# A change to a kernel

A Trainium2 kernel in raw Bass. Each change is traced through the code before it is run; then its result is given, and at the end why.

## The inputs

From the reference program:

~~~python
D_MODEL = 1024
BATCH = 1
SEQ = 1024
DEPTH = 1
DEC_BATCH = 1
DEC_SEQ = 64
PAST_LEN = 512
CHUNK = 64
D_MIX = D_MODEL
D_SSM = D_MIX // 2
D_CONV = D_MIX - D_SSM
SSM_GROUP = 16
N_SSM_GROUPS = D_SSM // SSM_GROUP
SSM_STATE = 64
CONV_WIDTH = 3
CONV_HEADS = 8
D_PROJ = D_SSM + 3 * D_CONV
N_EXPERTS = 64
TOP_K = 6
N_EXPERT_GROUPS = 8
TOPK_GROUPS = 4
D_EXPERT = 256
D_SHARED = D_EXPERT
ROUTED_SCALE = 2.5
MOE_BLOCK = 128
DEEPNORM_ALPHA = (2.0 * DEPTH) ** 0.25
DEEPNORM_BETA = (8.0 * DEPTH) ** -0.25
LN_EPS = 1e-5
RMS_EPS = 1e-6
kernel_name = 'hybrid_s5_shortconv_moe_stream'
~~~

The reference program's inputs, by name, type and shape:

~~~text
x_prompt: float32 [1, 1024, 1024]
x_sample: float32 [1, 64, 1024]
state_ssm_re: float32 [1, 1, 32, 64]
state_ssm_im: float32 [1, 1, 32, 64]
cache_conv: float32 [1, 1, 2, 512]
ln_in_g: float32 [1024]
ln_in_b: float32 [1024]
w_in: float32 [1, 1024, 2048]
lam_re: float32 [1, 32, 64]
lam_im: float32 [1, 32, 64]
log_dt: float32 [1, 32]
ssm_b_re: float32 [1, 32, 64, 16]
ssm_b_im: float32 [1, 32, 64, 16]
ssm_c_re: float32 [1, 32, 16, 64]
ssm_c_im: float32 [1, 32, 16, 64]
ssm_d: float32 [1, 512]
w_glu: float32 [1, 512, 512]
b_glu: float32 [1, 512]
conv_w: float32 [1, 3, 512]
beta_ssm: float32 [1, 512]
beta_conv: float32 [1, 512]
w_out: float32 [1, 1024, 1024]
ln1_g: float32 [1, 1024]
ln1_b: float32 [1, 1024]
w_router: float32 [1, 1024, 64]
router_bias: float32 [1, 64]
w_gate: float32 [1, 64, 1024, 256]
w_up: float32 [1, 64, 1024, 256]
w_down: float32 [1, 64, 256, 1024]
ws_gate: float32 [1, 1024, 256]
ws_up: float32 [1, 1024, 256]
ws_down: float32 [1, 256, 1024]
ln2_g: float32 [1, 1024]
ln2_b: float32 [1, 1024]
~~~

## The kernel

This version passes the check below. Parts that the changes do not touch are left out, as marked.

~~~python
from contextlib import ExitStack
import numpy as np
import concourse.bass as bass
from concourse import mybir
ALU = mybir.AluOpType
ACT = mybir.ActivationFunctionType
F32 = mybir.dt.float32
F32R = mybir.dt.float32r
I32 = mybir.dt.int32
BF16 = mybir.dt.bfloat16
P = 128
D = 1024
KD = D // P
N_PROMPT = 1024
N_SAMPLE = 64
N_TOK = N_PROMPT + N_SAMPLE
N_TILES = (N_TOK + P - 1) // P
LAST_ROWS = N_TOK - (N_TILES - 1) * P
ROWS = N_TILES * P
D_HALF = 512
KH = D_HALF // P
GROUPS = 32
GC = 16
STATE = 64
GT = P // GC
T = 8
NK = N_TOK // T
NKP = N_PROMPT // T
# ... lines 29 to 36 left out
TOK_CHUNKS = [(0, CW), (CW, CW), (2 * CW, N_TOK - 2 * CW)]
# ... lines 38 to 74 left out
def trunk_stage(nc, io, keep, co):
    with ExitStack() as ctx:
# ... lines 77 to 87 left out
        crow = m.sb("crow", [P, KH, P])
        crow_sw = m.sb("crow_sw", [P, KH, P])
# ... lines 90 to 107 left out
        def dup(dst, src, order):
            return [(dst[:, 64 * h:64 * h + 64], src[w]) for h, w in enumerate(order)]
        @block.sync
        def _(sp):
# ... lines 112 to 114 left out
            for k, (src, order) in enumerate((
                    (lr, (0, 1)), (li, (0, 1)), (h0, (0, 1)), (h0, (1, 0)))):
                slot = (0, 1, 3, 4)[k]
                for dst, s in dup(rows[:, slot, :], src, order):
                    sp.dma_start(dst, s).then_inc(s_par, 16)
            with nc.allow_non_contiguous_dma(reason="a column of step sizes"):
# ... lines 121 to 130 left out
        def _(act):
# ... lines 132 to 135 left out
            c_re = io.ssm_c_re[0].rearrange("(m g) c p -> (g c) m p", m=KH)
            c_im = io.ssm_c_im[0].rearrange("(m g) c p -> (g c) m p", m=KH)
# ... lines 138 to 186 left out
        def _(pe):
# ... lines 188 to 194 left out
            for v, src in enumerate((crow, crow_sw)):
                for k in range(KH):
# ... lines 197 to 209 left out
        def _(v):
# ... lines 211 to 302 left out
            tt(tmp[2], ai, lr, ALU.mult)
            link(tt(tmp[3], ar1, li, ALU.mult))
            tt(tmp[0], tmp[0], tmp[1], ALU.add)
            link(tt(tmp[2], tmp[3], tmp[2], ALU.subtract))
            qr, nqi = t[:, 0, :], t[:, 1, :]
            tt(qr, tmp[0], den, ALU.mult)
            link(tt(nqi, tmp[2], den, ALU.mult))
            layer_norm(7)
            sg = co.sign[:, 0:1]
            link(ts(nqi, nqi, sg, None, ALU.mult))
            tt(co.nsi[:, :, :], pi[:, :, :], sg.unsqueeze(2).to_broadcast([P, GROUPS, 9]), ALU.mult)
            tt(co.prs[:, :, :], pr[:, :, :], sg.unsqueeze(2).to_broadcast([P, GROUPS, 9]), ALU.mult)
            link(ts(co.npi[:, :, :], pi[:, :, :], -1.0, None, ALU.mult))
            layer_norm(8)
            v.wait_ge(s_b, 32)
            v.tensor_copy(bsw[0:64, :, :], bs[64:128, :, :])
            link(v.tensor_copy(bsw[64:128, :, :], bs[0:64, :, :]))
            qrb, nqb = bc(qr, 2, GC), bc(nqi, 2, GC)
            tt(tb[:, 0], bs[:, :, :], qrb, ALU.mult)
            link(tt(tb[:, 1], bsw[:, :, :], nqb, ALU.mult))
            link(tt(co.bb[:, :, :], tb[:, 0], tb[:, 1], ALU.add))
            layer_norm(9)
            tt(tb[:, 0], bsw[:, :, :], qrb, ALU.mult)
            link(tt(tb[:, 1], bs[:, :, :], nqb, ALU.mult))
            link(tt(co.bbsw[:, :, :], tb[:, 0], tb[:, 1], ALU.subtract))
            layer_norm(10)
            tt(tmp[0], h0, pr[:, :, 8], ALU.mult)
            link(tt(tmp[1], h0sw, co.nsi[:, :, 8], ALU.mult))
            v.tensor_copy(co.h0[:, :], h0)
            link(tt(co.ah0[:, :], tmp[0], tmp[1], ALU.subtract))
            v.tensor_copy(co.turn[:, 0, :], cos)
            v.tensor_copy(co.turn[:, 1, :], sin)
            v.tensor_copy(co.turn[:, 2, :], mag)
            for k, dst in enumerate((co.cs, co.csw)):
                v.wait_ge(s_part, 2 + k)
                v.tensor_copy(dst[:, :], pso[:, 1 + k, :])
def mixing_stage(nc, io, keep, co):
    with ExitStack() as ctx:
        m = Pools(nc, ctx, "mix")
        RING = 3
        hT = keep.hT
        gT, ycT = keep.gT[:, :, 0:N_TOK], keep.ycT[:, :, 0:N_TOK]
        win = m.sb("win", [P, RING, KD, P])
        v_sb = m.sb("v", [P, N_TOK])
        gb = m.sb("gb", [P, N_TOK])
        cv = m.sb("cv", [P, N_TOK + 4])
        SAMPLE = N_PROMPT + 2
        cacheT = m.sb("cacheT", [P, KH, 2])
        taps = m.sb("taps", [P, KH, 3])
        u = m.sb("u", [P, GT, NK])
        bt = m.sb("bt", [P, GT, P])
        btsw = m.sb("btsw", [P, GT, P])
        bp = m.sb("bp", [P, GT, P])
        c1 = m.sb("c1", [P, GT, (T + 1) * GC])
        c2 = m.sb("c2", [P, GT, T * GC])
        toep = m.sb("toep", [P, GT, P])
        kf = m.sb("kf", [GC, GT, 2 * T, GC])
        dd = m.sb("dd", [GC, GROUPS, GC])
        t1, t2 = m.sb("t1", [P, GT * (T + 1) * GC]), m.sb("t2", [P, GT * (T + 1) * GC])
        cos, sin, dec = (m.sb(n, [P, GT, NK]) for n in ("cos", "sin", "dec"))
        q1, q2 = m.sb("q1", [P, GT * NKP // 2]), m.sb("q2", [P, GT * NKP // 2])
        w, g = m.sb("w", [P, GT, NK]), m.sb("g", [P, GT, NK])
        hc, hs = m.sb("hc", [P, GT, NK]), m.sb("hs", [P, GT, NK])
        y = m.sb("y", [P, GT, NK])
        fin = m.sb("fin", [P, 2, 2, GROUPS])
        swap = m.sb("swap", [P, P])
        fo = m.sb("fo", [GROUPS, 2, P])
        proj = m.ps("proj", [P, 3, 512])
        sb = m.ps("ssm", [P, 4, 512])
        misc = m.ps("misc", [P, 512])
        s_w = [m.sem(f"w{i}") for i in range(RING)]
        s_small, s_const = m.sem("small"), m.sem("const")
        s_proj, s_pact, s_pdve = m.sem("proj"), m.sem("pact"), m.sem("pdve")
        s_uout = [m.sem(f"uout{c}") for c in range(KH)]
        s_uin, s_yout, s_yin = m.sem("uin"), m.sem("yout"), m.sem("yin")
        s_bp, s_bpt, s_bt, s_c, s_k, s_kev, s_kdma, s_toep = (
            m.sem(n) for n in ("bp", "bpt", "bt", "c", "k", "kev", "kdma", "toep"))
        s_tab, s_bu, s_app, s_hch, s_y, s_yev = (m.sem(n) for n in ("tab", "bu", "app", "hch", "y", "yev"))
        s_rot, s_gel = m.sem("rot"), m.sem("gel")
        s_cv, s_gbr, s_conv = m.sem("cv"), m.sem("gbr"), m.sem("conv")
# ... lines 383 to 391 stand in the diff
        for kind, _ in tiles:
            for _ in TOK_CHUNKS:
                if kind == "gc":
                    dve_n += 1
                    emptied.append((s_pdve, dve_n))
                else:
                    act_n += 1
                    emptied.append((s_pact, act_n))
        first = {o: 3 * i for i, o in enumerate(tiles)}
        pact_after = {o: emptied[first[o] + 2][1] for o in tiles}
        @block.sync
        def _(sp):
            def weight(i):
                kind, c = tiles[i]
                if i >= RING:
                    sp.wait_ge(s_proj, 3 * (i - RING) + 3)
                col = (column[kind] + c) * P
                sp.dma_start(win[:, i % RING, :, :],
                             io.w_in[0].rearrange("(k p) n -> p k n", p=P)[:, :, col:col + P]).then_inc(s_w[i % RING], 16)
            sent = [0]
            def weights(n):
                while sent[0] < min(n, len(tiles)):
                    weight(sent[0])
                    sent[0] += 1
            weights(3)
            with nc.allow_non_contiguous_dma(reason="per-channel rows"):
                sp.dma_start(cacheT[:, :, 0], io.cache_conv[0, 0, 0].rearrange("(c p) -> p c", p=P)).then_inc(s_small, 16)
                sp.dma_start(cacheT[:, :, 1], io.cache_conv[0, 0, 1].rearrange("(c p) -> p c", p=P)).then_inc(s_small, 16)
                for k in range(3):
                    sp.dma_start(taps[:, :, k], io.conv_w[0, k].rearrange("(c p) -> p c", p=P)).then_inc(s_small, 16)
            sp.dma_start(dd[:, :, :], io.ssm_d[0].rearrange("(g c) -> g c", c=GC).partition_broadcast(GC)).then_inc(s_small, 16)
            done = 0
            for kind, c in order:
                if kind in column:
                    done += 1
# ... lines 427 to 439 stand in the diff
                                     kf[:, :, T - s:2 * T - s, :]).then_inc(s_toep, 16)
                if kind == "Y":
                    sp.wait_ge(s_yev, 3 * (c + 1))
                    yd = io.yd[c * P:(c + 1) * P, :].rearrange("(g c) (t k) -> t c g k", g=GT, t=T)
                    for s in range(T):
                        sp.dma_start(yd[s], y[GC * s:GC * (s + 1), :, :]).then_inc(s_yout, 16)
                    sp.wait_ge(s_yout, 16 * T * (c + 1))
                    sp.dma_start(gT[:, c, :], io.yd[c * P:(c + 1) * P, :]).then_inc(s_yin, 16)
                weights(done + 3)
            n_out = 0
            sp.wait_ge(s_finc, 2)
            for k, (re, im) in enumerate(((io.out_ssm_re_p, io.out_ssm_im_p), (io.out_ssm_re_s, io.out_ssm_im_s))):
                sp.dma_start(re[0, 0], fo[:, k, 0:STATE]).then_inc(s_out, 16)
                sp.dma_start(im[0, 0], fo[:, k, STATE:P]).then_inc(s_out, 16)
                n_out += 2
            sp.wait_ge(s_out, 16 * n_out)
            sp.wait_ge(s_cvout, 16 * 4 * KH)
            sp.wait_ge(s_yin, 16 * KH)
        @block.scalar
        def _(act):
            n = 0
            for kind, c in order:
                if kind in ("u", "v", "gb"):
                    for (lo, ln) in TOK_CHUNKS:
                        i = first[(kind, c)] + TOK_CHUNKS.index((lo, ln))
                        act.wait_ge(s_proj, i + 1)
                        src = proj[:, i % 3, 0:ln]
                        if kind == "u":
                            dst = gT[:, c, :].rearrange("p (s k) -> p k s", s=T)[:, lo // T:(lo + ln) // T, :]
                            src = src.rearrange("p (k s) -> p k s", s=T)
                        elif kind == "v":
                            dst = v_sb[:, lo:lo + ln]
                            if c and lo == 0:
                                act.wait_ge(s_cv, c)
                        else:
                            dst = gb[:, lo:lo + ln]
# ... lines 476 to 482 stand in the diff
                        act.wait_ge(s_bpt, 2 * c + h + 1)
                        src = sb[:, h, :].rearrange("p (g q) -> p g q", g=4)
                        act.activation(bt[:, 4 * h:4 * h + 4, :], src, ACT.Copy).then_inc(s_bt, 1)
                        act.activation(btsw[:, 4 * h:4 * h + 4, 0:64], src[:, :, 64:128], ACT.Copy).then_inc(s_bt, 1)
                        act.activation(btsw[:, 4 * h:4 * h + 4, 64:128], src[:, :, 0:64], ACT.Copy).then_inc(s_bt, 1)
                if kind == "Y":
                    if c:
                        act.wait_ge(s_yout, 16 * T * c)
                    for j, (g0, gn) in enumerate(TRIPLES):
                        act.wait_ge(s_y, 3 * c + j + 1)
                        act.activation(y[:, g0:g0 + gn, :], sb[:, j, 0:gn * NK].rearrange("p (g k) -> p g k", g=gn),
                                       ACT.Copy).then_inc(s_yev, 1)
        @block.gpsimd
        def _(pool):
            link = chain(pool, s_g)
            def product(outr, outi, ar, ai, br, bi, t):
                link(pool.tensor_tensor(t[0], ar, br, ALU.mult))
                link(pool.tensor_tensor(t[1], ai, bi, ALU.mult))
                link(pool.tensor_tensor(t[2], ar, bi, ALU.mult))
                link(pool.tensor_tensor(t[3], ai, br, ALU.mult))
                link(pool.tensor_tensor(outr, t[0], t[1], ALU.subtract))
                link(pool.tensor_tensor(outi, t[2], t[3], ALU.add))
            def unit(c, s, t):
                link(pool.tensor_tensor(t[0], c, c, ALU.mult))
                link(pool.tensor_tensor(t[1], s, s, ALU.mult))
                link(pool.tensor_tensor(t[2], t[0], t[1], ALU.add))
                link(pool.tensor_scalar(t[2], t[2], -0.5, 1.5, ALU.mult, ALU.add))
                link(pool.tensor_tensor(c, c, t[2], ALU.mult))
                link(pool.tensor_tensor(s, s, t[2], ALU.mult))
            cr, ci, mg = (co.turn[:, k, :] for k in range(3))
            tmp = [q1[:, k * GROUPS:(k + 1) * GROUPS] for k in range(4)]
            for k in range(3):
                link(pool.tensor_tensor(mg, mg, mg, ALU.mult))
                product(cr, ci, cr, ci, cr, ci, tmp)
                unit(cr, ci, tmp)
            link(pool.tensor_copy(co.decay[:, :], mg))
            for lvl in range(7):
                link(pool.tensor_copy(co.er[:, :, lvl], cr))
                link(pool.tensor_scalar(co.eis[:, :, lvl], ci, co.sign[:, 0:1], None, ALU.mult))
                if lvl < 6:
                    product(cr, ci, cr, ci, cr, ci, tmp)
                    unit(cr, ci, tmp)
            link(pool.memset(kf[:, :, :, :], 0.0))
            link(pool.memset(cv[:, 0:2], 0.0))
            link(pool.memset(hc[:, :, 0:1], 0.0))
            link(pool.memset(hs[:, :, 0:1], 0.0))
            link(pool.memset(hs[:, :, NKP:NKP + 1], 0.0))
            link(pool.memset(swap[:, :], 0.0))
            link(pool.affine_select(out=swap[:, :], in_=swap[:, :], compare_op=ALU.not_equal, fill=-1.0,
                                    base=-64, pattern=[[-1, P]], channel_multiplier=1))
            link(pool.affine_select(out=swap[:, :], in_=swap[:, :], compare_op=ALU.not_equal, fill=1.0,
                                    base=64, pattern=[[-1, P]], channel_multiplier=1))
            pool.wait_ge(s_small, 16 * 6)
            pool.tensor_tensor(dd[:, :, :], dd[:, :, :], bc(keep.ident[0:GC, 0:GC], 1, GROUPS),
                               ALU.mult).then_inc(s_const, 1)
            pool.wait_ge(s_const, 1)
            for c in range(KH):
                gs = slice(GT * c, GT * (c + 1))
                if c:
                    pool.wait_ge(s_app, c)
                link(pool.memset(cos[:, :, 0:1], 1.0))
                link(pool.memset(sin[:, :, 0:1], 0.0))
                for lvl in range(7):
                    n = 1 << lvl
                    er, ei = bc(co.er[:, gs, lvl], 2, n), bc(co.eis[:, gs, lvl], 2, n)
                    a, b = (t[:, 0:GT * n].rearrange("p (g k) -> p g k", g=GT) for t in (q1, q2))
                    link(pool.tensor_tensor(a, cos[:, :, 0:n], er, ALU.mult))
                    link(pool.tensor_tensor(b, sin[:, :, 0:n], ei, ALU.mult))
                    link(pool.tensor_tensor(cos[:, :, n:2 * n], a, b, ALU.subtract))
                    link(pool.tensor_tensor(a, sin[:, :, 0:n], er, ALU.mult))
                    link(pool.tensor_tensor(b, cos[:, :, 0:n], ei, ALU.mult))
                    link(pool.tensor_tensor(sin[:, :, n:2 * n], a, b, ALU.add))
                link(pool.tensor_copy(cos[:, :, NKP:NK], cos[:, :, 0:NK - NKP]))
                link(pool.tensor_copy(sin[:, :, NKP:NK], sin[:, :, 0:NK - NKP]))
                link(pool.tensor_copy(dec[:, :, :], bc(co.decay[:, gs], 2, NK)))
                link(pool.memset(dec[:, :, 0:1], 0.0))
                pool.memset(dec[:, :, NKP:NKP + 1], 0.0).then_inc(s_tab, 1)
                pool.wait_ge(s_tab, c + 1)
            with nc.allow_non_contiguous_dma(reason="a few columns"):
                for c in range(KH):
                    pool.wait_ge(s_cv, c + 1)
                    for dst, col in ((io.out_conv_p, N_PROMPT), (io.out_conv_s, N_TOK + 2)):
                        for k in range(2):
                            pool.dma_start(dst[0, 0, k, c * P:(c + 1) * P].rearrange("(p a) -> p a", a=1),
                                           cv[:, col + k:col + k + 1]).then_inc(s_cvout, 16)
        @block.tensor
        def _(pe):
            pn = 0
            for kind, c in order:
                if kind in column:
                    i = tiles.index((kind, c))
                    pe.wait_ge(s_w[i % RING], 16 * (i // RING + 1))
                    for lo, ln in TOK_CHUNKS:
                        if pn >= 3:
                            pe.wait_ge(*emptied[pn - 3])
                        for k in range(KD):
                            mm = pe.matmul(proj[:, pn % 3, 0:ln], win[:, i % RING, k, :], hT[:, k, lo:lo + ln],
# ... lines 580 to 586 stand in the diff
                    for h in range(2):
# ... lines 588 to 593 stand in the diff
                            gi = 4 * h + q
                            mm = pe.matmul(sb[0:GC, 2 + h, q * P:(q + 1) * P], co.bb[:, GT * c + gi, :],
# ... lines 596 to 605 stand in the diff
                            pe.matmul(sb[:, a, q * NK:(q + 1) * NK], bt[:, g0 + q, :], u[:, g0 + q, :],
                                      start=True, stop=True)
                        for q in range(gn):
                            mm = pe.matmul(sb[:, b, q * NK:(q + 1) * NK], btsw[:, g0 + q, :], u[:, g0 + q, :],
                                           start=True, stop=True)
                        mm.then_inc(s_bu, 1)
                if kind == "Y":
                    pe.wait_ge(s_toep, 16 * T * (c + 1))
                    pe.wait_ge(s_rot, c + 1)
                    for j, (g0, gn) in enumerate(TRIPLES):
                        for q in range(gn):
                            o, gi = sb[:, j, q * NK:(q + 1) * NK], g0 + q
                            pe.matmul(o, toep[:, gi, :], u[:, gi, :], start=True, stop=False)
                            pe.matmul(o, c1[:, gi, GC:(T + 1) * GC], hc[:, gi, :], start=False, stop=False)
                            mm = pe.matmul(o, c2[:, gi, :], hs[:, gi, :], start=False, stop=True)
                        mm.then_inc(s_y, 1)
            pe.wait_ge(s_fin, KH)
            for k in range(2):
                pe.matmul(misc[0:GROUPS, k * P:(k + 1) * P], fin[:, k, 0, :], keep.ident[:, :], start=True, stop=False)
                mm = pe.matmul(misc[0:GROUPS, k * P:(k + 1) * P], fin[:, k, 1, :], swap[:, :], start=False, stop=True)
            mm.then_inc(s_finp, 1)
        @block.vector
        def _(v):
            link = chain(v, s_v)
            tt, ts, stt = v.tensor_tensor, v.tensor_scalar, v.scalar_tensor_tensor
            v.wait_ge(s_small, 16 * 6)
            def coefficients(c):
                gs = slice(GT * c, GT * (c + 1))
                a = t1[:, 0:GT * T * GC].rearrange("p (g s c) -> p g s c", g=GT, s=T)
                b = t2[:, 0:GT * T * GC].rearrange("p (g s c) -> p g s c", g=GT, s=T)
                def shaped(x, n):
                    return x[:, 0:GT * n * GC].rearrange("p (g s c) -> p g s c", g=GT, s=n)
                if c:
                    v.wait_ge(s_bpt, 2 * c)
                tt(a, bc(co.bb[:, gs, :], 2, T), bc(co.pr[:, gs, 0:T][:, :, ::-1], 3, GC), ALU.mult)
                link(tt(b, bc(co.bbsw[:, gs, :], 2, T), bc(co.nsi[:, gs, 0:T][:, :, ::-1], 3, GC), ALU.mult))
                link(tt(bp[:, :, :].rearrange("p g (s c) -> p g s c", c=GC), a, b, ALU.subtract), s_bp)
                if c:
                    v.wait_ge(s_y, 3 * c)
                cs = co.cs[:, P * c:P * (c + 1)].rearrange("p (g c) -> p g c", c=GC)
                csw = co.csw[:, P * c:P * (c + 1)].rearrange("p (g c) -> p g c", c=GC)
                a9, b9 = shaped(t1, T + 1), shaped(t2, T + 1)
                link(tt(a9, bc(cs, 2, T + 1), bc(co.prs[:, gs, :], 3, GC), ALU.mult))
                link(tt(b9, bc(csw, 2, T + 1), bc(co.npi[:, gs, :], 3, GC), ALU.mult))
                link(tt(c1[:, :, :].rearrange("p g (s c) -> p g s c", c=GC), a9, b9, ALU.add))
# ... lines 651 to 656 stand in the diff
                    v.wait_ge(s_toep, 16 * T * c)
                for h in range(2):
                    cp = v.tensor_copy(kf[:, 4 * h:4 * h + 4, T:2 * T, :],
                                       sb[0:GC, 2 + h, :].rearrange("p (g s c) -> p g s c", g=4, s=T))
                cp.then_inc(s_kev, 1)
                v.wait_ge(s_kev, c + 1)
                tt(kf[:, :, T, :], kf[:, :, T, :], dd[:, gs, :], ALU.add).then_inc(s_kdma, 1)
            def scan(c):
                gs = slice(GT * c, GT * (c + 1))
                v.wait_ge(s_tab, c + 1)
                for j, (g0, gn) in enumerate(TRIPLES):
                    a, b = (0, 1) if j % 2 == 0 else (2, 3)
                    v.wait_ge(s_bu, 3 * c + j + 1)
                    x1 = t1[:, g0 * NK:(g0 + gn) * NK].rearrange("p (g k) -> p g k", g=gn)
                    x2 = t2[:, g0 * NK:(g0 + gn) * NK].rearrange("p (g k) -> p g k", g=gn)
                    pa = sb[:, a, 0:gn * NK].rearrange("p (g k) -> p g k", g=gn)
                    pb = sb[:, b, 0:gn * NK].rearrange("p (g k) -> p g k", g=gn)
                    tt(x1, pa, cos[:, g0:g0 + gn, :], ALU.mult)
                    link(tt(x2, pb, sin[:, g0:g0 + gn, :], ALU.mult), s_hch)
                flat = [x[:, 0:GT * NK].rearrange("p (g k) -> p g k", g=GT) for x in (t1, t2)]
                link(tt(w[:, :, :], flat[0], flat[1], ALU.add))
                link(tt(w[:, :, NKP], w[:, :, NKP], co.ah0[:, gs], ALU.add))
                link(v.tensor_tensor_scan(g[:, :, :].rearrange("p g k -> p (g k)"),
                                          dec[:, :, :].rearrange("p g k -> p (g k)"),
                                          w[:, :, :].rearrange("p g k -> p (g k)"), 0.0, ALU.mult, ALU.add))
                if c == 0:
                    v.wait_ge(s_const, 1)
                for dst, tab in ((hc, cos), (hs, sin)):
                    tt(dst[:, :, 1:NKP], g[:, :, 0:NKP - 1], tab[:, :, 0:NKP - 1], ALU.mult)
                    tt(dst[:, :, NKP + 1:NK], g[:, :, NKP:NK - 1], tab[:, :, NKP:NK - 1], ALU.mult)
                for k, last in enumerate((NKP - 1, NK - 1)):
                    tt(fin[:, k, 0, gs], g[:, :, last], cos[:, :, last], ALU.mult)
                    f = tt(fin[:, k, 1, gs], g[:, :, last], sin[:, :, last], ALU.mult)
                link(f, s_app)
                link(v.tensor_copy(hc[:, :, NKP], co.h0[:, gs]), s_rot)
                for k in range(2):
                    f = ts(fin[:, k, 1, gs], fin[:, k, 1, gs], co.sign[:, 0:1], None, ALU.mult)
                link(f, s_fin)
            def gate(c):
                for j, (lo, ln) in enumerate(TOK_CHUNKS):
                    i = first[("gc", c)] + j
                    v.wait_ge(s_proj, i + 1)
                    if j == 0:
                        v.wait_ge(s_pact, pact_after[("v", c)])
                        if c:
                            v.wait_ge(s_cvout, 16 * 4 * c)
                    for a, b, shift in ((lo, min(lo + ln, N_PROMPT), 2), (max(lo, N_PROMPT), lo + ln, 4)):
                        if a < b:
                            mu = tt(cv[:, a + shift:b + shift], proj[:, i % 3, a - lo:b - lo], v_sb[:, a:b], ALU.mult)
                    link(mu, s_pdve)
                link(v.tensor_copy(cv[:, SAMPLE:SAMPLE + 2], cacheT[:, c, :]), s_cv)
            def conv(c):
                v.wait_ge(s_const, 1)
                x = t1[:, 0:N_TOK + 2]
                n = N_TOK + 2
                link(ts(x, cv[:, 0:n], taps[:, c, 0:1], None, ALU.mult))
                link(stt(out=x, in0=cv[:, 1:n + 1], scalar=taps[:, c, 1:2], in1=x, op0=ALU.mult, op1=ALU.add))
                link(stt(out=x, in0=cv[:, 2:n + 2], scalar=taps[:, c, 2:3], in1=x, op0=ALU.mult, op1=ALU.add))
                v.wait_ge(s_pact, pact_after[("gb", c)])
                tt(ycT[:, c, 0:N_PROMPT], t1[:, 0:N_PROMPT], gb[:, 0:N_PROMPT], ALU.mult)
# ... lines 717 to 724 stand in the diff
                if kind == "gb":
                    conv(c)
            v.wait_ge(s_finp, 1)
            v.tensor_copy(fo[:, :, :].rearrange("p a b -> p (a b)"), misc[0:GROUPS, 0:2 * P]).then_inc(s_finc, 2)
def output_stage(nc, io, keep):
    with ExitStack() as ctx:
        m = Pools(nc, ctx, "out")
        w = Names()
        w.out_h, w.out_l = m.sb("wo_h", [P, KD, D], F32R), m.sb("wo_l", [P, KD, D], F32R)
        w.in_h, w.in_l = m.sb("wi_h", [P, KD, 2 * D_EXP], F32R), m.sb("wi_l", [P, KD, 2 * D_EXP], F32R)
        w.dn_h, w.dn_l = m.sb("wd_h", [P, 2, D], F32R), m.sb("wd_l", [P, 2, D], F32R)
        w.rt_h, w.rt_l = m.sb("wr_h", [P, KD, N_EXP], F32R), m.sb("wr_l", [P, KD, N_EXP], F32R)
        w.eps = m.sb("eps", [P, 2])
        w.rr = m.sb("rr", [P, N_TILES, 2])
        gate_stage(nc, io, keep, w)
        project_stage(nc, io, keep, w)
def gate_stage(nc, io, keep, w):
    with ExitStack() as ctx:
        m = Pools(nc, ctx, "glu")
        gT, ycT = keep.gT, keep.ycT
        gn = m.sb("gn", [P, KH, N_TOK])
        w_glu = m.sb("w_glu", [P, KH, D_HALF])
        bglu = m.sb("bglu", [P, KH])
        beta = m.sb("beta", [P, KD])
        sig = m.sb("sig", [P, 2, CW])
        sq = m.sb("sq", [P, 2, CW])
        sqt = keep.scores[:, :, :].rearrange("p t e -> p (t e)")
        raw = m.sb("raw", [P, 3, D])
        ssq = m.sb("ssq", [P, 2, ROWS])
        ones = m.sb("ones", [P, 1])
        pl = m.ps("pl", [P, 4, 512])
        pm = m.ps("pm", [P, 512])
        s_wg, s_small = m.sem("wg"), m.sem("small")
        s_raw = [m.sem(f"raw{k}") for k in range(3)]
        s_const, s_g, s_v = m.sem("const"), m.sem("gch"), m.sem("vch")
        s_gelu, s_glu, s_sig, s_mix, s_sq, s_added = (m.sem(n) for n in ("gelu", "glu", "sig", "mix", "sq", "added"))
        s_ysq, s_ss, s_rt, s_high = (m.sem(n) for n in ("ysq", "ss", "rt", "high"))
        s_low_dve, s_low_pool = m.sem("lowv"), m.sem("lowp")
        block = ctx.enter_context(nc.Block())
        glu = [(ch, mo) for ch in range(len(TOK_CHUNKS)) for mo in range(KH)]
        def added(n):
            return (KH - 1) * (n // KH) + n % KH
        PIECES = [("out", k) for k in range(KD)] + [("rt", 0)] + [("in", k) for k in range(KD // 2)] + [("dn", 0), ("dn", 1)]
        AFTER = [range(0), range(0, 1), range(1, 2), range(2, 4), range(4, 5), range(5, 7), range(7, 8), range(8, 10),
                 range(10, 11), range(11, 12), range(12, 14), range(14, 15)]
        def place(j):
            kind, k = PIECES[j]
            at = raw[:, j % 3, :]
            if kind == "out":
                return at, w.out_h[:, k, :], w.out_l[:, k, :]
            if kind == "dn":
                return at, w.dn_h[:, k, :], w.dn_l[:, k, :]
            if kind == "in":
                pair = slice(2 * k, 2 * k + 2)
                return at.rearrange("p (k n) -> p k n", k=2), w.in_h[:, pair, :], w.in_l[:, pair, :]
            return (at[:, 0:KD * N_EXP].rearrange("p (k n) -> p k n", k=KD), w.rt_h[:, :, :], w.rt_l[:, :, :])
        def loads(j):
            return sum(2 if PIECES[i][0] == "in" else 1 for i in range(j % 3, j + 1, 3))
        @block.sync
        def _(sp):
            sp.dma_start(w_glu[:, :, :], io.w_glu[0].rearrange("(k p) n -> p k n", p=P)).then_inc(s_wg, 16)
            with nc.allow_non_contiguous_dma(reason="per-channel rows"):
                sp.dma_start(bglu[:, :], io.b_glu[0].rearrange("(c p) -> p c", p=P)).then_inc(s_small, 16)
                sp.dma_start(beta[:, 0:KH], io.beta_ssm[0].rearrange("(c p) -> p c", p=P)).then_inc(s_small, 16)
                sp.dma_start(beta[:, KH:KD], io.beta_conv[0].rearrange("(c p) -> p c", p=P)).then_inc(s_small, 16)
            sources = {"out": io.w_out, "dn": io.ws_down}
            for j, (kind, k) in enumerate(PIECES):
                if j >= 3:
                    if PIECES[j - 3][0] == "out":
                        sp.wait_ge(s_low_dve, j - 2)
                    else:
                        sp.wait_ge(s_low_pool, j - 2 - KD)
                at = place(j)[0]
                if kind == "in":
                    for half, src in enumerate((io.ws_gate, io.ws_up)):
                        src = src[0].rearrange("(k p) n -> p k n", p=P)[:, 2 * k:2 * k + 2, :]
                        sp.dma_start(at[:, :, D_EXP * half:D_EXP * (half + 1)], src).then_inc(s_raw[j % 3], 16)
                elif kind == "rt":
                    sp.dma_start(at, io.w_router[0].rearrange("(k p) n -> p k n", p=P)).then_inc(s_raw[j % 3], 16)
                else:
                    sp.dma_start(at, sources[kind][0, k * P:(k + 1) * P, :]).then_inc(s_raw[j % 3], 16)
        @block.scalar
        def _(act):
            act.wait_ge(s_const, 1)
            for c in range(KH):
                act.activation(gn[:, c, :].rearrange("p (k s) -> p s k", s=T),
                               gT[:, c, 0:N_TOK].rearrange("p (s k) -> p s k", s=T),
                               ACT.Gelu_apprx_tanh).then_inc(s_gelu, 1)
            act.wait_ge(s_small, 48)
            def square(n):
# ... lines 815 to 819 left out
                dst = ssq[:, 0, lo:lo + ln] if mo == 0 else sq[:, n % 2, 0:ln]
                act.activation(dst, gT[:, mo, lo:lo + ln], ACT.Square).then_inc(s_sq, 1)
# ... lines 822 to 842 left out
        def _(pool):
            link = chain(pool, s_g)
            link(pool.memset(gT[:, :, N_TOK:], 0.0))
            link(pool.memset(ycT[:, :, N_TOK:], 0.0))
            link(pool.memset(ssq[:, :, N_TOK:], 0.0))
# ... lines 848 to 850 left out
            for lo, ln in TOK_CHUNKS:
                total = ssq[:, 1, lo:lo + ln]
                for c in range(KH):
# ... lines 854 to 863 left out
        def _(pe):
# ... lines 865 to 870 left out
            pe.wait_ge(s_gelu, KH)
            per = CW // P
            for n, (ch, mo) in enumerate(glu):
# ... lines 874 to 876 left out
                for k in range(KH):
                    mm = pe.matmul(pl[:, n % 4, 0:ln], w_glu[:, k, mo * P:(mo + 1) * P],
                                   gn[:, k, lo:lo + ln], start=(k == 0), stop=(k == KH - 1))
                mm.then_inc(s_glu, 1)
                if n == 2 * KH + 1:
                    pe.wait_ge(s_ysq, 1)
                    squares(1, range(N_TILES))
                if mo == 2 and ch:
                    pe.wait_ge(s_added, added(KH * ch - 1))
# ... lines 886 to 889 left out
        def _(v):
# ... lines 891 to 893 left out
            v.wait_ge(s_gelu, KH)
# ... lines 895 to 919 left out
def project_stage(nc, io, keep, w):
    with ExitStack() as ctx:
# ... lines 922 to 956 left out
        def _(act):
            def in_high(i):
                if i >= 2:
                    act.wait_ge(s_po, 2 * (i - 1))
                for part, src in enumerate((gT, ycT)):
                    act.activation(in_h[:, i % 2, KH * part:KH * (part + 1), :], src[:, :, i * P:(i + 1) * P],
# ... lines 963 to 1018 left out
        def _(pe):
# ... lines 1020 to 1026 left out
            def project(i, h):
# ... lines 1028 to 1031 left out
                for part in range(2):
                    ks = slice(KH * part, KH * (part + 1))
                    mm = split_product(po[:, n % 2, part, :], (in_h[:, i % 2, ks, :], in_l[:, i % 2, ks, :]),
                                       (w.out_h[:, ks, :], w.out_l[:, ks, :]), slice(512 * h, 512 * (h + 1)))
# ... lines 1036 to 1052 left out
            def down(i):
# ... lines 1054 to 1058 left out
                for h in range(2):
                    split_product(pt[:, h, :], (hid_h, hid_l), (w.dn_h, w.dn_l),
                                  slice(512 * h, 512 * (h + 1))).then_inc(s_pd, 1)
            def enter(i):
# ... lines 1063 to 1066 left out
                split_product(pm[:, 0:N_EXP], (x_h, x_l), (w.rt_h, w.rt_l), slice(0, N_EXP)).then_inc(s_rl, 1)
                split_product(pg[:, :], (x_h, x_l), (w.in_h, w.in_l), slice(0, 2 * D_EXP)).then_inc(s_pg, 1)
# ... lines 1069 to 1082 left out
        def _(v):
            link = chain(v, s_v)
            tt, stt = v.tensor_tensor, v.scalar_tensor_tensor
            def in_low(i):
                for part, src in enumerate((gT, ycT)):
                    ks = slice(KH * part, KH * (part + 1))
# ... lines 1089 to 1092 left out
            def total(i, h):
                n = 2 * i + h
                cols = slice(512 * h, 512 * (h + 1))
# ... lines 1096 to 1130 left out
            def add_shared(i):
                v.wait_ge(s_tok[i % 3], 16 * (i // 3 + 1))
                for h in range(2):
                    cols = slice(512 * h, 512 * (h + 1))
# ... lines 1135 to 1154 left out
def routing_stage(nc, io, keep, rt):
    with ExitStack() as ctx:
        m = Pools(nc, ctx, "route")
        NT, NE, NG = N_TILES, N_EXP, N_EGRP
# ... lines 1159 to 1162 left out
        gs = m.sb("gs", [P, NT, NG])
# ... lines 1164 to 1238 left out
        def _(v):
# ... lines 1240 to 1250 left out
            link(tt(gs[:, :, :], g8[:, :, :, 0], g8[:, :, :, 1], ALU.add))
            other, own = bc(gs[:, :, :], 2, NG), bc(gs[:, :, :], 3, NG)
# ... lines 1253 to 1333 left out
def expert_stage(nc, io, keep, rt):
    with ExitStack() as ctx:
# ... lines 1336 to 1471 left out
        def _(pool):
            bound = pool.to_reg(N_TOK - 1)
# ... lines 1474 to 1523 left out
        def _(pe):
# ... lines 1525 to 1531 left out
            def up(n, par):
# ... lines 1533 to 1536 left out
                split_product(p_gu[:, par, :], (x_h[:, par], x_l[:, par]), (up_h[:, par], up_l[:, par]),
                              slice(0, 2 * D_EXP)).then_inc(up_done, 1)
            def down(n, par):
# ... lines 1540 to 1544 left out
                for h in range(2):
                    mm = split_product(p_dn[:, h, :], (hid_h[:, par], hid_l[:, par]), (dn_h[:, par], dn_l[:, par]),
                                       slice(512 * h, 512 * (h + 1)))
# ... lines 1548 to 1730 left out
def build(nc, args):
    io = Names()
    io.x_prompt, io.x_sample, io.state_ssm_re = args["x_prompt"], args["x_sample"], args["state_ssm_re"]
    io.state_ssm_im, io.cache_conv, io.ln_in_g = args["state_ssm_im"], args["cache_conv"], args["ln_in_g"]
    io.ln_in_b, io.w_in, io.lam_re = args["ln_in_b"], args["w_in"], args["lam_re"]
    io.lam_im, io.log_dt, io.ssm_b_re = args["lam_im"], args["log_dt"], args["ssm_b_re"]
    io.ssm_b_im, io.ssm_c_re, io.ssm_c_im = args["ssm_b_im"], args["ssm_c_re"], args["ssm_c_im"]
    io.ssm_d, io.w_glu, io.b_glu = args["ssm_d"], args["w_glu"], args["b_glu"]
    io.conv_w, io.beta_ssm, io.beta_conv = args["conv_w"], args["beta_ssm"], args["beta_conv"]
    io.w_out, io.ln1_g, io.ln1_b = args["w_out"], args["ln1_g"], args["ln1_b"]
    io.w_router, io.router_bias, io.w_gate = args["w_router"], args["router_bias"], args["w_gate"]
    io.w_up, io.w_down, io.ws_gate = args["w_up"], args["w_down"], args["ws_gate"]
    io.ws_up, io.ws_down, io.ln2_g = args["ws_up"], args["ws_down"], args["ln2_g"]
    io.ln2_b, io.out_y_p, io.out_y_s = args["ln2_b"], args["out_y_p"], args["out_y_s"]
    io.out_ssm_re_p, io.out_ssm_im_p, io.out_conv_p = args["out_ssm_re_p"], args["out_ssm_im_p"], args["out_conv_p"]
    io.out_ssm_re_s, io.out_ssm_im_s, io.out_conv_s = args["out_ssm_re_s"], args["out_ssm_im_s"], args["out_conv_s"]
    def dram(name, shape):
        return nc.dram_tensor(name, shape, F32, kind="Internal").ap()
    io.resid = dram("resid", (ROWS, D))
    io.ud = dram("ud", (D_HALF, N_TOK))
    io.yd = dram("yd", (D_HALF, N_TOK))
    io.tok = dram("tok", (ROWS, D))
    io.acc = dram("acc", (ROWS, D))
    with ExitStack() as ctx:
# ... lines 1755 to 1758 left out
        with ExitStack() as half:
            h = Pools(nc, half, "keep")
            keep.gT = h.sb("gT", [P, KH, ROWS])
            keep.ycT = h.sb("ycT", [P, KH, ROWS])
            with ExitStack() as first:
                f = Pools(nc, first, "co")
                keep.hT = f.sb("hT", [P, KD, N_TOK])
# ... lines 1766 to 1774 left out
                co.cs = f.sb("cs", [P, KH * P])
                co.csw = f.sb("csw", [P, KH * P])
# ... lines 1777 to 1802 left out
_OUTS = [("out_y_p", (1, 1024, 1024)), ("out_y_s", (1, 64, 1024)),
         ("out_ssm_re_p", (1, 1, 32, 64)), ("out_ssm_im_p", (1, 1, 32, 64)), ("out_conv_p", (1, 1, 2, 512)),
         ("out_ssm_re_s", (1, 1, 32, 64)), ("out_ssm_im_s", (1, 1, 32, 64)), ("out_conv_s", (1, 1, 2, 512))]
def kernel(**inputs):
# ... lines 1807 to 1812 left out
    for name in _INS:
        a = _np.ascontiguousarray(inputs[name])
        arrays[f"in_{name}_dram"] = a
        args[name] = nc.dram_tensor(f"in_{name}_dram", a.shape, _mybir.dt.from_np(a.dtype), kind="ExternalInput").ap()
    for name, shape in _OUTS:
        args[name] = nc.dram_tensor(f"{name}_dram", shape, _mybir.dt.from_np(_np.dtype("float32")),
                                    kind="ExternalOutput").ap()
# ... lines 1820 to 1822 left out
~~~

## The check

Each version is built for the chip and then run in the instruction-level simulator with its race detector on. The run must end, and the outputs must be finite and agree with the reference within bounds. A version can fail by a data race, a semaphore race, a deadlock, NaN or inf, wrong values, a read of memory that it has not written, or a refusal by the build. The simulator fills memory that was never written with NaN and refuses most reads of bytes that still belong to an earlier tile. The race detector takes semaphore waits and drains, with what follows from them, as order. Queue order serves between TensorE's matmuls and transposes, except in the row-tile case below; on another engine it does not order a compute instruction's write after an earlier compute instruction's read, whatever the distance. It also counts as data races, when nothing orders them, two engines on one PSUM bank and 32-partition quadrant, reads included; two matmuls from different row tiles of one tiling mode into one bank and quadrant; and two Pool instructions in which different Q7 cores both read or both write the same 16 partitions, the cores being counted from each operand's start partition. A wait on an engine's compute instruction covers its earlier compute instructions. Most reads of SBUF or PSUM bytes last written under another tensor's name are refused, padding included.

## Change 1, to the kernel above

~~~diff
--- before.py
+++ after.py
@@ -383,9 +383,10 @@
         s_cvout, s_fin, s_finp, s_finc, s_out = m.sem("cvout"), m.sem("fin"), m.sem("finp"), m.sem("finc"), m.sem("out")
         s_v, s_g, s_cvr = m.sem("vch"), m.sem("gch"), m.sem("cvr")
         block = ctx.enter_context(nc.Block())
-        order = [("u", 0), ("u", 1), ("S", 0), ("u", 2), ("Y", 0), ("S", 1), ("u", 3), ("v", 0), ("Y", 1), ("S", 2),
-                 ("gc", 0), ("gb", 0), ("v", 1), ("Y", 2), ("S", 3), ("gc", 1), ("gb", 1), ("v", 2), ("Y", 3),
-                 ("gc", 2), ("gb", 2), ("v", 3), ("gc", 3), ("gb", 3)]
+        order = [("u", 0), ("u", 1), ("u", 2), ("T", 0), ("u", 3), ("S", 0), ("v", 0), ("gc", 0), ("Y", 0),
+                 ("T", 1), ("gb", 0), ("S", 1), ("v", 1), ("gc", 1), ("Y", 1),
+                 ("T", 2), ("gb", 1), ("S", 2), ("v", 2), ("gc", 2), ("Y", 2),
+                 ("T", 3), ("gb", 2), ("S", 3), ("v", 3), ("gc", 3), ("Y", 3), ("gb", 3)]
         column = {"u": 0, "gb": KH, "gc": 2 * KH, "v": 3 * KH}
         tiles = [o for o in order if o[0] in column]
         emptied, act_n, dve_n = [], 0, 0
@@ -427,13 +428,14 @@
                 if kind == "u":
                     sp.wait_ge(s_pact, pact_after[("u", c)])
                     sp.dma_start(io.ud[c * P:(c + 1) * P, :], gT[:, c, :]).then_inc(s_uout[c], 16)
-                if kind == "S":
+                if kind == "T":
                     sp.wait_ge(s_uout[c], 16)
                     if c:
                         sp.wait_ge(s_y, 3 * c)
                     ud = io.ud[c * P:(c + 1) * P, :].rearrange("(g c) (s k) -> s c g k", g=GT, s=T)
                     for s in range(T):
                         sp.dma_start(u[GC * s:GC * (s + 1), :, :], ud[s]).then_inc(s_uin, 16)
+                if kind == "S":
                     sp.wait_ge(s_kdma, c + 1)
                     for s in range(T):
                         sp.dma_start(toep[GC * s:GC * (s + 1), :, :].rearrange("p g (t c) -> p g t c", c=GC),
@@ -476,7 +478,7 @@
                             if c and lo == 0:
                                 act.wait_ge(s_conv, c)
                         act.activation(dst, src, ACT.Copy).then_inc(s_pact, 1)
-                if kind == "S":
+                if kind == "T":
                     if c:
                         act.wait_ge(s_bu, 3 * c)
                     for h in range(2):
@@ -580,7 +582,7 @@
                                            start=(k == 0), stop=(k == KD - 1))
                         mm.then_inc(s_proj, 1)
                         pn += 1
-                if kind == "S":
+                if kind == "T":
                     pe.wait_ge(s_bp, c + 1)
                     if c:
                         pe.wait_ge(s_yev, 3 * c)
@@ -588,6 +590,7 @@
                         for q in range(4):
                             tr = pe.transpose(sb[:, h, q * P:(q + 1) * P], bp[:, 4 * h + q, :], keep.ident[:, :])
                         tr.then_inc(s_bpt, 1)
+                if kind == "S":
                     pe.wait_ge(s_c, c + 1)
                     for h in range(2):
                         for q in range(4):
@@ -596,10 +599,11 @@
                                            c1[:, gi, 0:T * GC], start=True, stop=True)
                     mm.then_inc(s_k, 1)
                     pe.wait_ge(s_bt, 6 * (c + 1))
-                    pe.wait_ge(s_kev, c + 1)
                     pe.wait_ge(s_uin, 16 * T * (c + 1))
                     for j, (g0, gn) in enumerate(TRIPLES):
                         a, b = (0, 1) if j % 2 == 0 else (2, 3)
+                        if j == 1:
+                            pe.wait_ge(s_kev, c + 1)
                         if j == 2:
                             pe.wait_ge(s_hch, 3 * c + 1)
                         for q in range(gn):
@@ -651,6 +655,8 @@
                 tt(a, bc(cs, 2, T), bc(co.npi[:, gs, 1:], 3, GC), ALU.mult)
                 link(tt(b, bc(csw, 2, T), bc(co.prs[:, gs, 1:], 3, GC), ALU.mult))
                 link(tt(c2[:, :, :].rearrange("p g (s c) -> p g s c", c=GC), a, b, ALU.subtract), s_c)
+            def lags(c):
+                gs = slice(GT * c, GT * (c + 1))
                 v.wait_ge(s_k, c + 1)
                 v.wait_ge(s_const, 1)
                 if c:
@@ -717,8 +723,10 @@
                 link(tt(ycT[:, c, N_PROMPT:N_TOK], t1[:, SAMPLE:SAMPLE + N_SAMPLE], gb[:, N_PROMPT:N_TOK],
                         ALU.mult), s_conv)
             for kind, c in order:
+                if kind == "T":
+                    coefficients(c)
                 if kind == "S":
-                    coefficients(c)
+                    lags(c)
                     scan(c)
                 if kind == "gc":
                     gate(c)
~~~

### Trace

1. The diff, hunk by hunk.
- `order` is rebuilt: a new kind `T`, and `gc`/`gb`/`v` interleaved with `S`/`Y`. `tiles`, `emptied`, `first` and `pact_after` derive from it.
- SP: the `u` loads (`s_uout`, `s_y`, `s_uin`) go to `T`; the `toep` loads (`s_kdma`, `s_toep`) stay at `S`.
- ACT: the `bt`/`btsw` evacuation of `sb` banks 0 and 1 goes to `T`.
- PE: transposes into banks 0 and 1 go to `T`; the lag matmuls into banks 2 and 3 and the BU matmuls stay at `S`.
- PE: `pe.wait_ge(s_kev, c + 1)` moves to just before triple j=1.
- DVE: `coefficients` splits, the tail becoming `lags(c)`.
- DVE dispatch: `coefficients(c)` at `T`; `lags(c)` and `scan(c)` at `S`.

2. PSUM at `T`. Could the transposes of c=1 overwrite Y0 results in banks 0 and 1? PE waits `s_yev, 3*c` = 3 there, and ACT raises that count once per triple of Y0. BU of c=0 was read by `scan(0)`, and Y0 on PE waited `s_rot` 1, which follows that scan. Banks 2 and 3 at S1 inherit the same two waits through PE queue order. No open pair.

3. The moved `s_kev` wait. Triple j=0 writes banks 0 and 1 while DVE may be copying `sb[0:GC, 2 + h, :]`, that is banks 2 and 3. Banks differ, so there is no collision. Triple j=1 uses a=2, b=3 and waits `s_kev` c+1 first. The count rises on `cp`, the second copy, and a wait on it covers the first. Triple j=2 returns to banks 0 and 1 after `s_hch` 3c+1, the linked read of j=0. ACT's reads of banks 0 and 1 are closed by `s_bt` 6(c+1).

4. SBUF at the moved places, c=1. `u` is overwritten by SP after `s_y` 3, so the Y0 reads are over, and the S0 BU reads precede these on PE. `toep` at S1 comes after that same SP wait. `bp` is rewritten after `s_bpt` 2; `c1` and `c2` after `s_y` 3; `bt` by ACT after `s_bu` 3. `kf` is rewritten after `s_toep` 128, still in `lags`. `hc` and `hs` in `scan(1)` come after the DVE's own `s_y` 3 in `coefficients(1)`. All ordered.

5. `t1` between T1 and S1: `gb0` runs `conv(0)` there, which uses `t1`. The values of `coefficients(1)` in `t1`/`t2` are already consumed by the linked `c2` write, and `scan(1)` refills `t1` afterwards. The body of `chain` is left out; `conv` ends with a linked instruction on `s_conv`. No value has to survive across it. In `lags`, `gs` is redefined, so the name is bound.

6. SP weight prefetch. After `u3`, done=4, so `weights(7)` has been asked for: tiles u0 to u3, v0, gc0, gb0. Tile 6 waits `s_proj` 12, the end of tile 3, which needs nothing later. SP then blocks at S0 on `s_kdma` 1, from `lags(0)`; that needs `s_k` 1 from PE's S0, reached after u3. It moves on.

7. First trips of DVE: `coefficients(0)`, `lags(0)`, `scan(0)` (waits `s_tab` 1), `gate(0)` (no `s_cvout` wait as c=0), `coefficients(1)`, `conv(0)`, `lags(1)`, `scan(1)` (waits `s_tab` 2), then `gate(1)`.

`scan(1)` needs Pool's second table, which waits `s_app` 1 from `scan(0)`. That is met.

8. `gate(1)` at `gc` 1: after `s_pact` for v1 it executes `v.wait_ge(s_cvout, 16 * 4 * c)` = 64. Who raises `s_cvout`? Only Pool's last loop does: `pool.dma_start(... cv[:, col + k:col + k + 1]).then_inc(s_cvout, 16)`, four DMAs per c after `s_cv` c+1; SP's final total of 16·4·KH accounts for exactly those.

When does Pool reach that loop? It stands after the whole table loop over c=0..3, and each trip after the first begins with `pool.wait_ge(s_app, c)`.
- c=1 needs `s_app` 1: `scan(0)`, done.
- c=2 needs `s_app` 2: `scan(1)`, done.
- c=3 needs `s_app` 3: `scan(2)`.

`s_app` rises once per scan, at `link(f, s_app)`.

9. Where is `scan(2)`? On DVE it sits at ("S", 2), and the new order reads ... ("S", 1), ("v", 1), ("gc", 1), ("Y", 1), ("T", 2), ("gb", 1), ("S", 2). So `gate(1)` comes before `scan(2)` on the same DVE stream.

With DVE stopped at 64, `s_app` stays at 2. Pool stops at c=3 in its table loop, never issues the `cv` DMAs, and `s_cvout` stays at 0. The cycle is DVE `gate(1)` → `s_cvout` → Pool → `s_app` 3 → DVE `scan(2)`, behind `gate(1)`.

10. Could the old order have had the same cycle? There gc 1 stood after ("S", 3), so `scan(2)` was already issued before `gate(1)`, Pool could finish its tables, and `s_cvout` could reach 64. The old gc 0 needs no output wait. The difference is created by the reordering. Could another engine release the new cycle? SP and ACT never raise `s_cvout` or `s_app`. The Pool block is printed whole from its first line to the output loop, and no hunk touches it.

11. Rest: PE at Y1 can run, but T2 waits `s_bp` 3 from `coefficients(2)`, also behind `gate(1)`; gc 1's PSUM slots stay unread. Everything then stands. Each later gate would also need earlier `cv` outputs, but the first one already stops the run.

12. Weighing: the PSUM and SBUF moves in steps 2 to 5 close on printed waits, so no race is expected ahead of the stop. The wait in `gate(1)` holds on every schedule, since it is fixed by two in-order streams and the only incrementer. The forecast is a deadlock in the mixing stage at the second `gc` tile.

Verdict before the run: it deadlocks (chance of passing: 2 in 100).

### Result

The version deadlocked.

~~~text
DeadlockException: Deadlock detected!
simulate(): machine quiescent with 24 timeline(s) still parked — deadlock:
  core 0 I-1546: parked on SemWait { wait: SyncWait { sync_type: semaphore, id: 125, ant_name: Some("mix_app"), wait_mode: sem_ge_imm, wait_value: Some(3), wait_reg: None }, receive_overhead_ns: 35 }
  core 0 I-2045: parked on SemWait { wait: SyncWait { sync_type: semaphore, id: 115, ant_name: Some("mix_bp"), wait_mode: sem_ge_imm, wait_value: Some(3), wait_reg: None }, receive_overhead_ns: 12 }
  core 0 I-2519: parked on SemWait { wait: SyncWait { sync_type: semaphore, id: 134, ant_name: Some("mix_cvout"), wait_mode: sem_ge_imm, wait_value: Some(64), wait_reg: None }, receive_overhead_ns: 7 }
[cut]
~~~

## Trying a fix

Steps 8, 9 and 11 found it: `mix_cvout` 64 is `gate(1)`, `mix_app` 3 is Pool's last table, `mix_bp` 3 is PE at T2. The message is cut after these. The repair must issue each `cv` output before the next gate, hence inside Pool's table loop.

~~~diff
--- before.py
+++ after.py
@@ -561,6 +561,5 @@
                 pool.memset(dec[:, :, NKP:NKP + 1], 0.0).then_inc(s_tab, 1)
                 pool.wait_ge(s_tab, c + 1)
-            with nc.allow_non_contiguous_dma(reason="a few columns"):
-                for c in range(KH):
+                with nc.allow_non_contiguous_dma(reason="a few columns"):
                     pool.wait_ge(s_cv, c + 1)
                     for dst, col in ((io.out_conv_p, N_PROMPT), (io.out_conv_s, N_TOK + 2)):
~~~

Pool now alternates table c and outputs c. `gate(c)` follows `scan(c)` and precedes `scan(c+1)` on DVE, so each Pool wait is met: `s_cv` c+1 needs only table c and outputs c-1, and `s_app` is already raised. Totals stay at 64 per c and 256. The new risk is that later tables depend on gates, which the order permits. A fault hidden behind the old stop, in a moved PSUM or SBUF use, remains possible. Chance of passing: 88 in 100.

The patched version passed the check.

The run confirms the cure in the simulator; it was not run on a chip. It adds more order than needed: "hence inside Pool's table loop" is true of block 0 alone, which, as long as Pool issues it, has to precede the fourth table's wait. Tables 1 to 3 now wait for the preceding gate, which gives up their overlap with it. "needs only table c and outputs c-1" is false: `gate(c)` also waits on `s_proj` and `s_pact`.

## Why change 1 failed

The deciding rule is in the code: each engine meets its waits in program order, so a wait whose only incrementer stands behind a wait on the same stream's later work can never be met. Before the change ("gc", 1) stood after ("S", 3), so Pool could finish its tables first. A chip would hang too; the Trainium skill's hang-debugging page names an unsatisfiable set of semaphore waits as a usual cause.

The trace in hindsight. Steps 8 and 9 decided it, and both hold. The counts stand on recount: four DMAs of 16 make 64, and two scans leave `s_app` at 2. Step 5 left `chain` open because its body is left out. Steps 2 to 5 found no race; the patched version keeps those moves and passed the simulator, which supports them there but settles nothing about the chip. No second fault showed.

To carry over. When a shared work order is rearranged, recheck every wait whose incrementer stands behind other waits on another engine: list what those waits still need, and whether the rearranged stream issues it before the wait.
